# Start-up sequence reordered: gain and first input transposes, first weight-high copy moved to VectorE, and a dedicated second unit in the first FFN turn

A Trainium2 kernel in raw Bass, reviewed for correctness before it was run.

## The reference

~~~python
import jax, jax.numpy as jnp
from jax import lax
import numpy as np
D_MODEL = 2048
BATCH = 1
SEQ = 256
DEPTH = 1
N_HEADS_MLA = 8
Q_LORA = 512
KV_LORA = 256
MLA_NOPE = 128
MLA_ROPE = 64
MLA_V = 128
MLA_QK = MLA_NOPE + MLA_ROPE
DIL_GROUPS = ((128, 1), (512, 4), (2048, 16))
N_DIL_GROUPS = len(DIL_GROUPS)
N_HEADS_DIL = 8
DIL_HEAD = 128
DIL_ROT = DIL_HEAD // 4
ROPE_THETA = 500000.0
D_FF = 5632
PLE_DIM = 256
EPS = 1e-6
Q_BLOCK = 128
NEG = -1e30
OFF_CQ = 0
OFF_CKV = OFF_CQ + Q_LORA
OFF_KR = OFF_CKV + KV_LORA
OFF_DIL = OFF_KR + MLA_ROPE
DIL_QKV = N_DIL_GROUPS * 3 * N_HEADS_DIL * DIL_HEAD
OFF_GATE = OFF_DIL + DIL_QKV
N_BRANCH = 2
D_IN = OFF_GATE + N_BRANCH * D_MODEL
kernel_name = "hybrid_mla_dilated_gated_macaron"
def rmsnorm(x, g):
    xf = x.astype(jnp.float32)
    y = xf * lax.rsqrt(jnp.mean(xf * xf, axis=-1, keepdims=True) + EPS)
    return (y * g.astype(jnp.float32)).astype(x.dtype)
def rope(x, pos):
    rd = x.shape[-1]
    half = rd // 2
    inv = ROPE_THETA ** (-jnp.arange(half, dtype=jnp.float32) * 2.0 / rd)
    ang = pos.astype(jnp.float32)[..., None] * inv
    cos = jnp.cos(ang)[:, :, None, :]
    sin = jnp.sin(ang)[:, :, None, :]
    xf = x.astype(jnp.float32)
    x1, x2 = xf[..., :half], xf[..., half:]
    return jnp.concatenate([x1 * cos - x2 * sin, x2 * cos + x1 * sin], axis=-1).astype(x.dtype)
def swiglu(h, wg, wu, wd):
    return (jax.nn.silu(h @ wg) * (h @ wu)) @ wd
def causal_block_attention(q, k, v):
    B, S, H, Dq = q.shape
    nq = S // Q_BLOCK
    qb = q.reshape(B, nq, Q_BLOCK, H, Dq).transpose(1, 0, 2, 3, 4)
    starts = jnp.arange(nq, dtype=jnp.int32) * Q_BLOCK
    kpos = jnp.arange(S, dtype=jnp.int32)
    def one_block(args):
        qi, s0 = args
        sc = jnp.einsum('bqhd,bkhd->bhqk', qi, k).astype(jnp.float32)
        qpos = s0 + jnp.arange(Q_BLOCK, dtype=jnp.int32)
        mask = kpos[None, :] <= qpos[:, None]
        pr = jax.nn.softmax(jnp.where(mask[None, None], sc, NEG), axis=-1)
        return jnp.einsum('bhqk,bkhd->bqhd', pr.astype(v.dtype), v)
    out = lax.map(one_block, (qb, starts))
    return out.transpose(1, 0, 2, 3, 4).reshape(B, S, H, v.shape[-1])
def dilated_window_attention(q, k, v, dil, n):
    B, S, H, Dh = q.shape
    L = S // dil
    Lp = -(-L // n) * n
    nb = Lp // n
    def phase_major(t):
        t = t.reshape(B, L, dil, H, Dh).transpose(0, 2, 1, 3, 4)
        return jnp.pad(t, ((0, 0), (0, 0), (0, Lp - L), (0, 0), (0, 0)))
    def windows(t):
        t = jnp.pad(phase_major(t), ((0, 0), (0, 0), (n, 0), (0, 0), (0, 0)))
        t = t.reshape(B, dil, nb + 1, n, H, Dh)
        return jnp.concatenate([t[:, :, :-1], t[:, :, 1:]], axis=3)
    qb = phase_major(q).reshape(B, dil, nb, n, H, Dh)
    kw = windows(k)
    vw = windows(v)
    sc = jnp.einsum('brnqhc,brnkhc->brnhqk', qb, kw).astype(jnp.float32)
    i = jnp.arange(n)[:, None]
    j = jnp.arange(2 * n)[None, :]
    dist = i + n - j
    band = (dist >= 0) & (dist <= n)
    keyok = ((jnp.arange(nb)[:, None] - 1) * n + jnp.arange(2 * n)[None, :]) >= 0
    valid = (band[None] & keyok[:, None, :])[None, None, :, None]
    m = jnp.max(jnp.where(valid, sc, NEG), axis=-1)
    e = jnp.where(valid, jnp.exp(sc - m[..., None]), 0.0)
    l = jnp.sum(e, axis=-1)
    o = jnp.einsum('brnhqk,brnkhc->brnqhc', (e / l[..., None]).astype(v.dtype), vw)
    o = o.reshape(B, dil, Lp, H, Dh)[:, :, :L].transpose(0, 2, 1, 3, 4).reshape(B, S, H, Dh)
    def back(s):
        s = s.transpose(0, 1, 2, 4, 3).reshape(B, dil, Lp, H)[:, :, :L]
        return s.transpose(0, 2, 1, 3).reshape(B, S, H)
    return o, back(m), back(l)
def setup_inputs(seed: int = 0) -> dict:
    key = jax.random.key(seed)
    ks = jax.random.split(key, 32)
    f32 = jnp.float32
    def nrm(k, shape, fan):
        return jax.random.normal(k, shape, f32) * fan ** -0.5
    def gain(k, shape):
        return 1.0 + 0.1 * jax.random.normal(k, shape, f32)
    Dp = DEPTH
    return {
        "x": jax.random.normal(ks[0], (BATCH, SEQ, D_MODEL), f32),
        "p": jax.random.normal(ks[1], (DEPTH, BATCH, SEQ, PLE_DIM), f32),
        "positions": jnp.arange(SEQ, dtype=jnp.int32)[None, :]
        + jax.random.randint(ks[2], (BATCH, 1), 0, 4096, dtype=jnp.int32),
        "g_ffn1": gain(ks[3], (Dp, D_MODEL)),
        "w1_gate": nrm(ks[4], (Dp, D_MODEL, D_FF), D_MODEL),
        "w1_up": nrm(ks[5], (Dp, D_MODEL, D_FF), D_MODEL),
        "w1_down": nrm(ks[6], (Dp, D_FF, D_MODEL), D_FF),
        "g_mix": gain(ks[7], (Dp, D_MODEL)),
        "w_in": nrm(ks[8], (Dp, D_MODEL, D_IN), D_MODEL),
        "g_cq": gain(ks[9], (Dp, Q_LORA)),
        "w_uq": nrm(ks[10], (Dp, Q_LORA, N_HEADS_MLA * MLA_QK), Q_LORA),
        "g_ckv": gain(ks[11], (Dp, KV_LORA)),
        "w_ukv": nrm(ks[12], (Dp, KV_LORA, N_HEADS_MLA * (MLA_NOPE + MLA_V)), KV_LORA),
        "g_q_mla": gain(ks[13], (Dp, MLA_QK)),
        "g_k_mla": gain(ks[14], (Dp, MLA_QK)),
        "g_q_dil": gain(ks[15], (Dp, N_DIL_GROUPS, DIL_HEAD)),
        "g_k_dil": gain(ks[16], (Dp, N_DIL_GROUPS, DIL_HEAD)),
        "w_br_mla": nrm(ks[17], (Dp, N_HEADS_MLA * MLA_V, D_MODEL), N_HEADS_MLA * MLA_V),
        "w_br_dil": nrm(ks[18], (Dp, N_HEADS_DIL * DIL_HEAD, D_MODEL), N_HEADS_DIL * DIL_HEAD),
        "w_o": nrm(ks[19], (Dp, D_MODEL, D_MODEL), D_MODEL),
        "g_ffn2": gain(ks[20], (Dp, D_MODEL)),
        "w2_gate": nrm(ks[21], (Dp, D_MODEL, D_FF), D_MODEL),
        "w2_up": nrm(ks[22], (Dp, D_MODEL, D_FF), D_MODEL),
        "w2_down": nrm(ks[23], (Dp, D_FF, D_MODEL), D_FF),
        "g_ple": gain(ks[24], (Dp, D_MODEL)),
        "w_ple_gate": nrm(ks[25], (Dp, D_MODEL, D_MODEL), D_MODEL),
        "w_ple_proj": nrm(ks[26], (Dp, PLE_DIM, D_MODEL), PLE_DIM),
    }
def reference(x, p, positions, g_ffn1, w1_gate, w1_up, w1_down, g_mix, w_in, g_cq, w_uq,
              g_ckv, w_ukv, g_q_mla, g_k_mla, g_q_dil, g_k_dil, w_br_mla, w_br_dil, w_o,
              g_ffn2, w2_gate, w2_up, w2_down, g_ple, w_ple_gate, w_ple_proj):
    B, S, _ = x.shape
    scale_mla = MLA_QK ** -0.5
    scale_dil = DIL_HEAD ** -0.5
    for i in range(DEPTH):
        x = x + 0.5 * swiglu(rmsnorm(x, g_ffn1[i]), w1_gate[i], w1_up[i], w1_down[i])
        h = rmsnorm(x, g_mix[i])
        proj = h @ w_in[i]
        cq = rmsnorm(proj[..., OFF_CQ:OFF_CKV], g_cq[i])
        q = (cq @ w_uq[i]).reshape(B, S, N_HEADS_MLA, MLA_QK)
        ckv = rmsnorm(proj[..., OFF_CKV:OFF_KR], g_ckv[i])
        kv = (ckv @ w_ukv[i]).reshape(B, S, N_HEADS_MLA, MLA_NOPE + MLA_V)
        k_nope, v = kv[..., :MLA_NOPE], kv[..., MLA_NOPE:]
        k_rope = jnp.broadcast_to(proj[:, :, None, OFF_KR:OFF_DIL], (B, S, N_HEADS_MLA, MLA_ROPE))
        k = jnp.concatenate([k_nope, k_rope], axis=-1)
        q = rmsnorm(q, g_q_mla[i])
        k = rmsnorm(k, g_k_mla[i])
        q = jnp.concatenate([q[..., :MLA_NOPE], rope(q[..., MLA_NOPE:], positions)], axis=-1) * scale_mla
        k = jnp.concatenate([k[..., :MLA_NOPE], rope(k[..., MLA_NOPE:], positions)], axis=-1)
        o_mla = causal_block_attention(q, k, v).reshape(B, S, N_HEADS_MLA * MLA_V)
        dqkv = proj[..., OFF_DIL:OFF_GATE].reshape(B, S, N_DIL_GROUPS, 3, N_HEADS_DIL, DIL_HEAD)
        outs, ms, ls = [], [], []
        for g, (win, dil) in enumerate(DIL_GROUPS):
            qg = rmsnorm(dqkv[:, :, g, 0], g_q_dil[i, g])
            kg = rmsnorm(dqkv[:, :, g, 1], g_k_dil[i, g])
            vg = dqkv[:, :, g, 2]
            qg = jnp.concatenate([rope(qg[..., :DIL_ROT], positions), qg[..., DIL_ROT:]], axis=-1) * scale_dil
            kg = jnp.concatenate([rope(kg[..., :DIL_ROT], positions), kg[..., DIL_ROT:]], axis=-1)
            o, m, l = dilated_window_attention(qg, kg, vg, dil, win // dil)
            outs.append(o)
            ms.append(m)
            ls.append(l)
        m_all = jnp.stack(ms, axis=0)
        l_all = jnp.stack(ls, axis=0)
        wgt = l_all * jnp.exp(m_all - jnp.max(m_all, axis=0, keepdims=True))
        wgt = wgt / jnp.sum(wgt, axis=0, keepdims=True)
        o_dil = jnp.einsum('gbsh,gbshc->bshc', wgt.astype(x.dtype), jnp.stack(outs, axis=0))
        o_dil = o_dil.reshape(B, S, N_HEADS_DIL * DIL_HEAD)
        gates = jax.nn.sigmoid(proj[..., OFF_GATE:].reshape(B, S, N_BRANCH, D_MODEL))
        merged = gates[:, :, 0] * (o_mla @ w_br_mla[i]) + gates[:, :, 1] * (o_dil @ w_br_dil[i])
        x = x + merged @ w_o[i]
        x = x + 0.5 * swiglu(rmsnorm(x, g_ffn2[i]), w2_gate[i], w2_up[i], w2_down[i])
        ple_gate = jax.nn.sigmoid(rmsnorm(x, g_ple[i]) @ w_ple_gate[i])
        x = x + ple_gate * (p[i] @ w_ple_proj[i])
    return x
_drawn_inputs = setup_inputs
def setup_inputs(seed=0):
    import zlib
    import numpy as np
    out = dict(_drawn_inputs(seed))
    spreads = {}
    factors = {'g_cq': 6.361,
     'g_ckv': 4.235,
     'g_q_mla': 6.081,
     'g_k_mla': 6.695,
     'g_q_dil': 6.84,
     'g_k_dil': 7.211,
     'g_ple': 37.093,
     'g_ffn2': 3.411}
    for name, (base, spread) in spreads.items():
        noise = np.random.default_rng([zlib.crc32(name.encode()), seed]).standard_normal(out[name].shape)
        drawn = base * np.exp(spread * noise) if base else spread * noise
        out[name] = __import__('jax').numpy.asarray(drawn.astype(out[name].dtype))
    for name, factor in factors.items():
        out[name] = (out[name] * factor).astype(out[name].dtype)
    return out
~~~

## The kernel before

This version passed the check below.

Parts that the change does not touch are left out, as marked.

~~~python
from contextlib import ExitStack
import concourse.bass as bass
from concourse import mybir
ALU = mybir.AluOpType
ACT = mybir.ActivationFunctionType
AX_X = mybir.AxisListType.X
F32 = mybir.dt.float32
F32R = mybir.dt.float32r
BF16 = mybir.dt.bfloat16
I32 = mybir.dt.int32
U16 = mybir.dt.uint16
ds = bass.ds
P = 128
BANK = 512
SLOTS = 4
UNIT = 1024
EPS = 1e-6
PRIMED = 1
WARM = 6
ROUND = 1.5 * 2.0 ** 23
TWO_PI_1 = 6.28125
TWO_PI_2 = 0.0019340515136718750
TWO_PI_3 = 6.283185307179586 - TWO_PI_1 - TWO_PI_2
PI_DOWN = 3.1415925
# ... lines 25 to 36 left out
def hybrid_layer(nc, out, x, p, positions, g_ffn1, w1_gate, w1_up, w1_down, g_mix, w_in, g_cq, w_uq,
# ... lines 38 to 40 left out
    _, S, D = x.shape
    FF = w1_gate.shape[2]
    PLE = p.shape[3]
    LQ, LKV = g_cq.shape[1], g_ckv.shape[1]
    QK = g_q_mla.shape[1]
    GROUPS, HD = g_q_dil.shape[1:]
    NOPE = HD
    ROPE = QK - NOPE
    H = w_br_dil.shape[1] // HD
    ROT = HD // 4
    LAT = LQ + LKV + ROPE
    OFF_GATE = LAT + GROUPS * 3 * H * HD
    NF = inverse_frequencies.shape[1]
    T, KD, KF = S // P, D // P, FF // P
    HQ, HK = H * QK // 2, H * (NOPE + HD) // 2
    assert T == 2 and D == 2 * UNIT and H * HD == UNIT and NF == ROPE // 2 + ROT // 2
    SCALE_MLA, SCALE_DIL = QK ** -0.5, HD ** -0.5
    NG = LQ // P + LKV // P
    FFN_TURNS, FFN_BODY = FF // BANK, 2 * KD // 2
    MERGE_TURNS, MERGE_BODY = D // BANK, 2 * (KD // 2 + H // 2)
# ... lines 61 to 65 left out
    UNITS = sum(counts)
    DOWN_ORDER = (0, 1, 2, 11, 3, 4, 16, 5, 17, 6, 18, 7, 19, 8, 20, 9, 21, 10, 12, 13, 14, 15)
    DOWN_PAIRS = (11, 16, 17, 18, 19, 20, 21)
    LAST_FAST = 2 * DOWN_ORDER.index(DOWN_PAIRS[-1])
    OUT_PAIRS = (2, 4)
    OUT_ORDER = ((0, 1, 2, 3, 4, 5, 6, 7), (0, 1, 2, 4, 3, 5, 6, 7))
    V0_PAIRS = (4, 6)
    PLE_PAIRS = (2, 4, 6)
    EARLY_CHUNKS = 8
    assert sorted(DOWN_ORDER) == list(range(KF // 2))
    assert all(n % SLOTS == 0 for n in counts)
    with ExitStack() as ctx:
        def sem(name):
            return ctx.enter_context(nc.semaphore(name))
        def sb(name, shape, dt=F32):
            return ctx.enter_context(nc.sbuf_tensor(name, shape, dt))
        ps = ctx.enter_context(nc.psum_tensor("ps", [P, 8, BANK], F32))
# ... lines 83 to 97 left out
        KB = 1024
# ... lines 99 to 123 left out
        FH, FL = at("FH", 0, [P, 4, 3, P], F32R), at("FL", 6 * KB, [P, 4, 3, P], F32R)
        sums, ends = at("sums", 12 * KB, [P, 4, BANK]), at("ends", 20 * KB, [P, 4, BANK])
        TH, TL = at("TH", 28 * KB, [P, 4, BANK], F32R), at("TL", 36 * KB, [P, 4, BANK], F32R)
# ... lines 127 to 168 left out
        KEYS = [GROUPS * (t + 1) for t in range(T)]
# ... lines 170 to 189 left out
        TH_w = [at(f"TH_w{q}", 24 * KB * q, [P, 4, BANK], F32R) for q in range(len(OUT_PAIRS))]
        TL_w = [at(f"TL_w{q}", (8 + 24 * q) * KB, [P, 4, BANK], F32R) for q in range(len(OUT_PAIRS))]
        sums_w = at("sums_w", 16 * KB, [P, 4, BANK])
        whole_w, forms_w = at("whole_w", 32 * KB, [P, 2, 2, S]), at("forms_w", 40 * KB, [P, 4, 2, P])
        FH_w, FL_w = at("FH_w", 96 * KB, [P, 4, 2, P], F32R), at("FL_w", 84 * KB, [P, 4, 2, P], F32R)
        sgp = at("sgp", 0, [P, T, UNIT])
        planes_q = [at(f"planes_q{t}", (48 + 4 * t) * KB, [P, 2, UNIT], U16) for t in range(T)]
        planes_qT = [at(f"planes_qT{t}", (56 + 4 * t) * KB, [P, 2, KD // 2, P], U16) for t in range(T)]
        hQ = whole("hQ", 32 * KB, [P, KD // 2, 2, S])
        hQ_16 = hQ[:, :, :, :].bitcast(U16).rearrange("p k a (s b) -> p k a s b", b=2)
        TH_p, TL_p = at("TH_p", 64 * KB, [P, 4, BANK], F32R), at("TL_p", 72 * KB, [P, 4, BANK], F32R)
        sums_p, ends_p = at("sums_p", 80 * KB, [P, 4, BANK]), at("ends_p", 92 * KB, [P, 4, BANK])
        whole_p, forms_p = at("whole_p", 24 * KB, [P, len(PLE_PAIRS), 2, S]), at("forms_p", 30 * KB, [P, 4, len(PLE_PAIRS), P])
        FH_p, FL_p = (at(name, where * KB, [P, 4, len(PLE_PAIRS), P], F32R) for name, where in (("FH_p", 36), ("FL_p", 42)))
        p_tok = at("p_tok", 16 * KB, [P, T, PLE])
        pTh, pTl = at("pTh", 18 * KB, [P, PLE // P, S], F32R), at("pTl", 20 * KB, [P, PLE // P, S], F32R)
        raw_in = [sem(f"raw_in{j}") for j in range(SLOTS)]
        hi_ready, lo_ready = sem("hi_ready"), sem("lo_ready")
        unit_done, first_hi = sem("unit_done"), sem("first_hi")
        raw_first, x_first, x_in = sem("raw_first"), sem("x_first"), [sem(f"x_in{j}") for j in range(4)]
        ident_in, row1_in, rows_in, consts_in, gains_in, p_in = (
            sem(n) for n in ("ident_in", "row1_in", "rows_in", "consts_in", "gains_in", "p_in"))
        ones_ready, gains_turned, gcol_ready, angles_ready, tables_ready = (
            sem(n) for n in ("ones_ready", "gains_turned", "gcol_ready", "angles_ready", "tables_ready"))
        ss_ready, var_ready, dev_ready, inv_ready = (sem(n) for n in ("ss_ready", "var_ready", "dev_ready", "inv_ready"))
        turned, tr_hi, tr_lo = sem("turned"), sem("tr_hi"), sem("tr_lo")
        left_apart, left_in, left_raw = sem("left_apart"), sem("left_in"), sem("left_raw")
        right_apart, right_raw = sem("right_apart"), sem("right_raw")
        right_in = [sem(f"right_in{t}") for t in range(T)]
        sig_ready, am_ready, a_raw, ah_ready, a_ready = (
            sem(n) for n in ("sig_ready", "am_ready", "a_raw", "ah_ready", "a_ready"))
        forms_raw, forms_hi, forms_ready, sums_ready, TH_ready, TL_ready, fast_done, p1_out, g1_free, ends_ready, ups_out, a_forms_raw, a_forms_hi, a_forms_ready, g1_out = (
            sem(n) for n in ("forms_raw", "forms_hi", "forms_ready", "sums_ready", "TH_ready", "TL_ready", "fast_done",
                             "p1_out", "g1_free", "ends_ready", "ups_out", "a_forms_raw", "a_forms_hi", "a_forms_ready", "g1_out"))
        planes_ready, planes_in = sem("planes_ready"), sem("planes_in")
        res_ready = sem("res_ready")
        lat_tok, lat_ss, lat_var, lat_dev, lat_ready = (
# ... lines 227 to 261 left out
        FAST_TURNS, FAST_PAIRS = range(1, FFN_TURNS - 1), (1, 3, 5)
# ... lines 263 to 265 left out
        TURN_FASTS = len(FAST_TURNS) * len(FAST_PAIRS)
        FFN_FASTS = TURN_FASTS + 2 * len(DOWN_PAIRS)
        MERGE_PAIRS, GATES = (2, 4, 6), 2 * (KD // 2)
        V0_FASTS = FFN_FASTS + len(V0_PAIRS)
        OUT_FASTS = V0_FASTS + (MERGE_TURNS - 1) * len(MERGE_PAIRS)
        FASTS = OUT_FASTS + 2 * len(OUT_PAIRS)
        PLE_HALF = KD + PLE // P
# ... lines 273 to 302 left out
        CHUNK_HIGHS = (4, 5, 6, 8, 9, 10, 12, 13)
        LATE_FORMS, LATE_HIGHS, LATE_RESTS = (0, 6, 14), (2, 8, 16), (5, 10, 18)
# ... lines 305 to 312 left out
        X_TURNS = ((3, 1, 1, (2, 3)), (7, 6, 2, (4, 5)), (10, 9, 3, (6, 7)))
# ... lines 314 to 318 left out
        LAST = [(0, 0, BANK, 4), (0, BANK, UNIT, 5), (1, 0, BANK, 6), (1, BANK, BANK + S, 7), (1, BANK + S, UNIT, 0)]
        PAIRS = [r * KD // 2 + (NG // 2 if r >= 2 else 0) for r in range(4)]
        C_PAIRS = PAIRS[1] + KD // 2
# ... lines 322 to 325 left out
        def _(sp):
# ... lines 327 to 424 left out
            Q_COLS, K_COLS, V_COLS = (LAT + a * UNIT for a in range(3))
# ... lines 426 to 501 left out
            for t in range(T):
                sp.wait_ge(res_ready, PRIMED + 12 + t + 1)
                sp.dma_start(out[0, t * P:(t + 1) * P, 0:UNIT], res[:, t, 0:UNIT]).then_inc(out_done, 16)
            for n, (t, c0, c1, b) in enumerate(LAST):
                sp.wait_ge(out_ready, n + 1)
# ... lines 507 to 534 left out
        def _(pe):
# ... lines 536 to 543 left out
            def wide_unit(n, j, k, hi, lo, b0, width, K, second=None):
                pe.wait_ge(lo_ready, n + 1)
                for t in range(T):
                    if t and second:
                        second()
                    mm = wide_tile(j, t, k, hi, lo, b0, width, K)
                mm.then_inc(unit_done, 1)
            def square_unit(n, j, k, hi, lo, b0, K):
                pe.wait_ge(lo_ready, n + 1)
                s = j % SLOTS
                for t in range(T):
                    for kk in range(2):
# ... lines 556 to 560 left out
                        mm = pe.matmul(ps[:, b0 + t, :], xl, wh[:, s, c], start=False, stop=last)
                mm.then_inc(unit_done, 1)
            def first_unit():
                for k in range(2):
                    pe.wait_ge(tr_hi, k + 1)
                    if k == 0:
                        pe.wait_ge(first_hi, 1)
                    else:
                        pe.wait_ge(hi_ready, 1)
                    for a in (hTh, hTl):
                        if a is hTl:
                            pe.wait_ge(tr_lo, k + 1)
                        for t in range(T):
                            pe.matmul(ps[:, 4 + t, :], a[:, k, t * P:(t + 1) * P], wh[:, 0, k * BANK:(k + 1) * BANK],
                                      start=(k == 0 and a is hTh), stop=False)
                pe.wait_ge(x_in[0], 16)
                turn(res, (1,), 1)
                pe.wait_ge(lo_ready, 1)
                for k in range(2):
                    for t in range(T):
                        mm = pe.matmul(ps[:, 4 + t, :], hTh[:, k, t * P:(t + 1) * P], wl[:, 0, k * BANK:(k + 1) * BANK],
                                       start=False, stop=False)
                mm.then_inc(unit_done, 1)
            def turn_x(v):
                for u, step, quarter, pairs in X_TURNS:
                    if u == v:
                        pe.wait_ge(x_in[quarter], 16)
                        for p in pairs:
                            turn(res, (p,), p % 4)
            def turn(src, pairs, b0):
                for n, p in enumerate(pairs):
                    for s in range(2):
                        for t in range(T):
                            mm = pe.transpose(ps[:, b0 + n, s * S + t * P:s * S + (t + 1) * P],
                                              src[:, t, (2 * p + s) * P:(2 * p + s + 1) * P], ident[:, :])
                    mm.then_inc(turned, 1)
            LEFT, RIGHT = range(KD // 4), range(KD // 4, KD // 2)
            def entry(r, j):
                if j == 0 and r != 2:
                    pe.wait_ge(tr_lo, 2 * PAIRS[r] + KD // 2)
                if j == 2 and r < 3:
                    pe.wait_ge(res_ready, PRIMED + 4 * r)
                    turn(res, RIGHT, 4)
            def first_turn(u0):
                for v in range(FFN_BODY):
                    p = v // 2
                    turn_x(v)
                    if v == 14:
                        pe.wait_ge(rows_in, 16 * 7)
                        n = 3 * KD + NG + 2
                        pe.transpose(ps[:, 0, 0:n], grow_rest[:, :], ident[0:n, 0:n]).then_inc(gains_turned, 1)
                    if v == 0:
                        first_unit()
                    else:
                        pe.wait_ge(tr_lo, 2 * p + 2)
                        square_unit(u0 + v, v, 2 * p, hTh, hTl, 4 + 2 * (v % 2), KD)
                pe.wait_ge(gcol_ready, 2)
            def gate_up(u0, f):
                r = 2 * f
                if f == 0:
                    first_turn(u0)
                else:
                    for j in range(KD // 2):
                        entry(r, j)
                        pe.wait_ge(tr_lo, 2 * PAIRS[r] + 2 * j + 2)
                        square_unit(u0 + j, j, 2 * j, hTh, hTl, 0, KD)
                    for j in range(KD // 2):
                        square_unit(u0 + KD // 2 + j, j, 2 * j, hTh, hTl, 4, KD)
                for m in range(1, FFN_TURNS):
                    if m in FAST_TURNS:
                        fast_turn(u0, f, m)
                last_of_turns(u0, f)
            def last_of_turns(u0, f):
                m = FFN_TURNS - 1
                pe.wait_ge(g1_free, (f + 1) * len(FAST_TURNS))
                for j in range(FFN_BODY):
# ... lines 637 to 661 left out
            def fast_pair(n, j, p, hi, lo, forms, sum_hi, sum_lo, first, last, b0, c12, c21, b1, count):
# ... lines 663 to 673 left out
                T1, T3, T2, T4 = ((sum_hi[:, a, :], sum_lo[:, a, :]) for a in range(4))
                pe.wait_ge(lo_ready, n + 1)
                product(b0, block(kb, 0), weights(s, 1), False, False)
                product(b1, block(ka, 0), weights(s, 0), first, last).then_inc(unit_done, 1)
                pe.wait_ge(lo_ready, n + 2)
                product(c12, S4, weights(s1, 1), False, False).then_inc(unit_done, 1)
                pe.wait_ge(TL_ready, 2 * count + 1)
                product(b1 + 2, S3, T3, first, last)
                product(b1 + 3, S1, T1, first, last)
                pe.wait_ge(TL_ready, 2 * count + 2)
                product(b1 + 1, S2, T2, first, last)
                product(c21, block(kb, 1), T4, False, False).then_inc(fast_done, 1)
            def down(u0, hi, lo, K, r, ready, blocks):
                chunks = 0
# ... lines 688 to 721 left out
            def score(first, u, scores, bank):
# ... lines 723 to 725 left out
                for c, keys, parts in scores(h, t):
                    for m, (q, k) in enumerate(parts):
                        mm = pe.matmul(flat[:, bank * BANK + c:bank * BANK + c + keys], q, k,
                                       start=(m == 0), stop=(m == len(parts) - 1))
                mm.then_inc(score_done, 1)
            def attention(first, scores, values, n_keys, prob, pT, score_bank, turned_bank, out_bank, between):
                def output(u):
# ... lines 733 to 737 left out
                    for m in range(n):
                        mm = pe.matmul(ps[:, out_bank + u % 2, 0:P], values(h, t, m), pT[:, m * P:(m + 1) * P],
                                       start=(m == 0), stop=(m == n - 1))
                    mm.then_inc(pv_done, 1)
                for u, (h, t) in enumerate(items):
                    if u + 1 < len(items):
                        score(first, u + 1, scores, score_bank)
                    pe.wait_ge(prob_ready, first + u + 1)
                    if u:
                        pe.wait_ge(pT_ready, first + u)
                    for m in range(n_keys * (t + 1)):
                        mm = pe.transpose(flat[:, turned_bank * BANK + m * P:turned_bank * BANK + (m + 1) * P],
                                          prob[:, u % 2, m * P:(m + 1) * P], ident[:, :])
                    mm.then_inc(prob_turned, 1)
                    if u:
                        output(u - 1)
                    between(u)
                output(len(items) - 1)
            pe.wait_ge(ones_ready, 1)
            for _ in range(WARM):
                pe.matmul(ps[:, 3, 0:P], ones[:, :], ones[:, :], start=True, stop=True)
            pe.wait_ge(ident_in, 16)
            pe.wait_ge(x_first, 16)
            turn(res, LEFT[0:1], 0)
            pe.wait_ge(row1_in, 16)
            pe.transpose(ps[:, 2, 0:KD], grow_1[:, :], ident[0:KD, 0:KD]).then_inc(gains_turned, 1)
            for _ in range(WARM // 2):
                pe.matmul(ps[:, 3, 0:P], ones[:, :], ones[:, :], start=True, stop=True)
            gate_up(U_GU1, 0)
            pe.wait_ge(sig_ready, T * FFN_TURNS)
            down(U_DOWN1, aTh, aTl, KF, 1, a_ready, 0)
            for k in range(KD):
                entry(1, k)
                if k % 2 == 0:
                    pe.wait_ge(tr_lo, 2 * PAIRS[1] + k + 2)
                wide_unit(U_LAT + k, k, k, hTh, hTl, 0, LAT, KD)
            for k in range(KD):
                if k == 0:
                    pe.wait_ge(tr_lo, 2 * PAIRS[1] + KD)
                if k == 5:
                    pe.wait_ge(lat_ready, 1)
                    turn(c_tok, range(NG // 2), 0)
                if not fast_v0(k):
                    wide_unit(U_V0 + k, k, k, hTh, hTl, 4, UNIT, KD)
                elif k % 2 == 0:
                    q = V0_PAIRS.index(k // 2)
                    if q == 0:
                        pe.wait_ge(tr_lo, 2 * C_PAIRS + NG)
                        pe.wait_ge(v_forms_ready, 1)
                    forms = [(FH_v[:, a, q, :], FL_v[:, a, q, :]) for a in range(4)]
# ... lines 788 to 801 left out
            def turn_heads(heads):
                for h in heads:
# ... lines 804 to 806 left out
                    for t in range(T):
                        mm = pe.transpose(ps[:, b, S + t * P:S + (t + 1) * P], kv_tok[:, t, c0:c0 + NOPE], ident[:, :])
                    mm.then_inc(mla_turned, 1)
            def mla_scores(h, t):
                q0 = t * P
# ... lines 812 to 816 left out
            for k in range(KD):
                if k == 10:
# ... lines 819 to 821 left out
                    for a in (1, 0):
                        for h2 in range(H // 2):
                            for t in range(T):
                                c0 = (h2 % 2) * S + t * P
                                mm = pe.transpose(ps[:, 4 + 2 * a + h2 // 2, c0:c0 + P],
                                                  rh[:, t, a, 2 * h2:2 * h2 + 2, :].rearrange("p h c -> p (h c)"),
                                                  ident[:, :])
                        mm.then_inc(mla_turned, 1)
                if k == 12:
                    pe.wait_ge(rT_q, 1)
# ... lines 832 to 952 left out
            for h in range(2):
                if h:
                    pe.wait_ge(psig_ready, 2)
                for k in range(KD):
                    if h == 0:
                        entry(3, k)
                        if k % 2 == 0:
                            pe.wait_ge(tr_lo, 2 * PAIRS[3] + k + 2)
                        if k == 10:
                            pe.wait_ge(p_in, 16)
                            pe.wait_ge(tr_lo, 2 * PAIRS[3] + KD)
                            for t in range(T):
                                for c in range(PLE // P):
                                    mm = pe.transpose(ps[:, 5, c * S + t * P:c * S + (t + 1) * P],
                                                      p_tok[:, t, c * P:(c + 1) * P], ident[:, :])
                            mm.then_inc(p_turned, 1)
                    if fast_ple(j):
                        if k % 2 == 0:
# ... lines 971 to 977 left out
                    elif h and k == KD - 1:
                        pe.wait_ge(lo_ready, U_PLE + j + 1)
                        wide_tile(j, 0, k, hTh, hTl, 0, UNIT, KD).then_inc(half_done, 1)
                        wide_tile(j, 1, k, hTh, hTl, 0, UNIT, KD).then_inc(unit_done, 1)
                    else:
                        wide_unit(U_PLE + j, j, k, hTh, hTl, 0, UNIT, KD)
# ... lines 984 to 987 left out
                    pe.wait_ge(p_g1_free, 1)
                if h == 0:
                    for k in range(PLE // P):
                        wide_unit(U_PLE + j, j, k, pTh, pTl, 4, UNIT, PLE // P)
                        j += 1
            pe.wait_ge(lo_ready, UNITS)
            for t, c0, c1, b in LAST:
                if b < 4:
                    pe.wait_ge(p_ends, 1)
                o = ps[:, b, 0:c1 - c0]
                for k in range(PLE // P):
                    s, ph, pl = (j + k) % SLOTS, pTh[:, k, t * P:(t + 1) * P], pTl[:, k, t * P:(t + 1) * P]
                    for m, (a, w) in enumerate(((ph, wh), (ph, wl), (pl, wh))):
                        mm = pe.matmul(o, a, w[:, s, c0:c1], start=(k + m == 0),
                                       stop=(k == PLE // P - 1 and m == 2))
                mm.then_inc(last_done, 1)
        @block.scalar
        def _(act):
            act.dma_start(ident[:, :], identity).then_inc(ident_in, 16)
            act.dma_start(grow_1[:, :], g_ffn1[0].rearrange("(k p) -> k p", p=P)).then_inc(row1_in, 16)
            act.wait_ge(ones_ready, 1)
            act.activation(early[:, :], ones[:, 0:1], ACT.Copy)
            def split(n, j):
                first = isinstance(n, int) and n < SLOTS
                act.wait_ge(raw_in[j % SLOTS], ((n - j % SLOTS) * (16 // SLOTS) + 16) if not isinstance(n, int)
                            else 16 * (n // SLOTS + 1))
                if not first:
                    act.wait_ge(unit_done, n - (SLOTS - 1))
                act.activation(wh[:, j % SLOTS, :], raw[:, j % SLOTS, :], ACT.Copy).then_inc(hi_ready, 1)
            def ahead(n, j):
                split(n + SLOTS, j)
            def root(src, dst, ready, count, done):
                act.wait_ge(ready, count)
                act.activation(dst, src, ACT.Sqrt).then_inc(done, 1)
            def high(dst, g0, before, pairs, b0):
                for n, p in enumerate(pairs):
                    act.wait_ge(turned, turned_by_pe(before + p + 1))
                    for s in range(2):
                        k = 2 * p + s
                        act.activation(dst[:, k, :], ps[:, b0 + n, s * S:(s + 1) * S], ACT.Copy,
                                       scale=gcol[:, g0 + k:g0 + k + 1]).then_inc(tr_hi, 1)
            LEFT, RIGHT = range(KD // 4), range(KD // 4, KD // 2)
            def squares(r, half):
                for t in range(T):
                    if r == 0:
                        act.wait_ge(x_in[2 * half + 1], 16)
                        act.wait_ge(x_in[2 * half], 16)
                        act.wait_ge(x_first, 16)
                    else:
                        act.wait_ge(res_ready, PRIMED + 4 * (r - 1) + 2 * half + t + 1)
# ... lines 1038 to 1047 left out
            def right_turned(j):
# ... lines 1049 to 1054 left out
                if 4 <= j < 4 + KD // 4:
                    act.wait_ge(right_raw, T)
                    for k in (2 * j, 2 * j + 1):
                        act.activation(hTh[:, k, :], hQ[:, k - KD // 2, 1, :], ACT.Copy,
                                       scale=gcol[:, 3 * KD + k:3 * KD + k + 1]).then_inc(tr_hi, 1)
            def entry(r, j):
                if r == 0 and j in (8, 11):
# ... lines 1062 to 1073 left out
            def gate_up(u0, f):
                for n in range(FFN_TURNS * FFN_BODY):
# ... lines 1076 to 1084 left out
                    if m == 0:
                        entry(2 * f, v)
                        if f == 0 and v == 13:
                            act.wait_ge(gains_turned, 2)
                            act.activation(gcol[:, KD:], ps[:, 0, 0:3 * KD + NG + 2], ACT.Copy).then_inc(gcol_ready, 1)
                        if v == 12:
                            act.wait_ge(forms_raw, f + 1)
# ... lines 1092 to 1103 left out
                    else:
                        if v == KD // 2 - 1 and f + m:
                            act.wait_ge(unit_done, u0 + n + 1)
                            act.wait_ge(inv_ready, 2 * f + 1)
                            silu(f, m, [ps[:, 6 + t if m else t, :] for t in range(T)])
                        if f and m == 0 and v == FFN_BODY - 1:
                            act.wait_ge(unit_done, u0 + n + 1)
                            act.activation(ends[:, 2:4, :], ps[:, 4:6, :], ACT.Copy).then_inc(ups_out, 1)
                        if m and v == 1:
# ... lines 1113 to 1192 left out
            def left_high(r, p):
                act.wait_ge(left_raw, T * r)
                for k in (2 * p, 2 * p + 1):
                    act.activation(hTh[:, k, :], hR[:, k, 1, :], ACT.Copy,
                                   scale=gcol[:, r * KD + k:r * KD + k + 1]).then_inc(tr_hi, 1)
            def down(u0, K, r, last_turn, meanwhile=None):
                for half in range(2):
# ... lines 1200 to 1221 left out
            def v_tile(g, b0):
                act.wait_ge(unit_done, (U_V0, U_V1, U_V2)[g] + KD)
                for t, done in ((1, v_right), (0, v_left)) if g == GROUPS - 1 else ((0, v_left), (1, v_right)):
                    act.activation(vd[:, g, t * UNIT:t * UNIT + BANK], ps[:, b0 + 2 * t, :], ACT.Copy,
                                   scale=inv[:, t:t + 1]).then_inc(done, 1)
            def square_heads(t, src, step, width):
                a = 0 if src is q_tok else 1
# ... lines 1229 to 1239 left out
                last.then_inc(mla_sq, 1)
            def exp(first, u, prob, n_keys, scale):
                h, t = items[u]
                n = n_keys * (t + 1) * P
                act.wait_ge(masked, first + u + 1)
                act.activation(prob[:, u % 2, 0:n], prob[:, u % 2, 0:n], ACT.Exp, bias=s_bias[:, u:u + 1],
                               scale=scale, accum_out=s_sum[:, u:u + 1]).then_inc(exp_done, 1)
            def attention(first, prob, pT, oh, n_keys, scale, turned_bank, out_bank, between):
                def out_high(u):
                    h, t = items[u]
                    act.wait_ge(pv_done, first + u + 1)
                    act.activation(oh[:, h, t * P:(t + 1) * P], ps[:, out_bank + u % 2, 0:P], ACT.Copy)\
                       .then_inc(o_hi, 1)
                for u, (h, t) in enumerate(items):
                    between(u - 1)
                    n = n_keys * (t + 1) * P
                    act.wait_ge(prob_turned, first + u + 1)
                    if u:
                        act.wait_ge(pv_done, first + u)
                    act.activation(pT[:, 0:n], banks(turned_bank, n), ACT.Copy).then_inc(pT_ready, 1)
                    if u + 1 < len(items):
                        exp(first, u + 1, prob, n_keys, scale)
                    if u:
                        out_high(u - 1)
                out_high(len(items) - 1)
                between(len(items) - 1)
            act.wait_ge(raw_first, 16)
            act.activation(wh[:, 0, 0:BANK], raw[:, 0, 0:BANK], ACT.Copy).then_inc(first_hi, 1)
            act.wait_ge(gains_turned, 1)
            act.activation(gcol[:, 0:KD], ps[:, 2, 0:KD], ACT.Copy).then_inc(gcol_ready, 1)
            act.wait_ge(gcol_ready, 1)
            high(hTh, 0, 0, (0,), 0)
            act.wait_ge(raw_in[0], 16)
            act.activation(wh[:, 0, BANK:UNIT], raw[:, 0, BANK:UNIT], ACT.Copy).then_inc(hi_ready, 1)
            split(1, 1)
            high(hTh, 0, 0, (1,), 1)
            split(2, 2)
            split(3, 3)
            gate_up(U_GU1, 0)
            def tables(k):
                if k in (2, 4, 6, 8):
                    n = k // 2 - 1
                    act.wait_ge(angles_ready, n + 1)
                    act.activation((sin, cos)[n % 2][:, n // 2, :], turns[:, :], ACT.Sin).then_inc(tables_ready, 1)
            down(U_DOWN1, KF, 1, lambda k: last_a(0, k), tables)
            for k in range(KD):
                ahead(U_LAT + k, k)
                entry(1, k)
                if k == 13:
                    act.wait_ge(v_forms_raw, 1)
                    act.activation(FH_v[:, :, :, :], forms_v[:, :, :, :], ACT.Copy).then_inc(v_forms_hi, 1)
            act.wait_ge(inv_ready, 2)
            for t in range(T):
                act.activation(c_tok[:, t, :], banks(2 * t, LAT), ACT.Copy, scale=inv[:, t:t + 1]).then_inc(lat_tok, 1)
            act.wait_ge(lat_tok, T)
            for t in range(T):
# ... lines 1296 to 1299 left out
            for k in range(KD):
                if k == KD - 1:
                    for t, done in ((0, v_left), (1, v_right)):
                        act.wait_ge(v_sum, t + 1)
                        act.activation(vd[:, 0, t * UNIT:(t + 1) * UNIT].rearrange("p (c d) -> p c d", c=2),
                                       ends_v[:, :, :].rearrange("p (c t) d -> p t c d", t=T)[:, t, :, :], ACT.Copy,
                                       scale=inv[:, t:t + 1]).then_inc(done, 1)
                if k == 5:
                    high(cTh, 4 * KD, C_PAIRS, range(NG // 2), 0)
# ... lines 1309 to 1543 left out
        def _(dve):
# ... lines 1545 to 1565 left out
            LEFT, RIGHT = range(KD // 4), range(KD // 4, KD // 2)
# ... lines 1567 to 1734 left out
            def left_rest(r, p):
                dve.wait_ge(tr_hi, 2 * (PAIRS[r] + p) + 2)
                for k in (2 * p, 2 * p + 1):
                    dve.scalar_tensor_tensor(out=hTl[:, k, :], in0=hR[:, k, 1, :],
                                             scalar=gcol[:, r * KD + k:r * KD + k + 1], in1=hTh[:, k, :].bitcast(F32),
                                             op0=ALU.mult, op1=ALU.subtract).then_inc(tr_lo, 1)
            def down(u0, K, r, factor, last_turn, meanwhile=None):
                for half in range(2):
                    for k in range(K):
                        if k == K - 1:
                            dve.wait_ge(unit_done, u0 + half * K + K)
                            for t in range(T):
                                part = res[:, t, half * UNIT:(half + 1) * UNIT]
# ... lines 1748 to 1779 left out
            def v0_forms(step):
                if step == 0:
                    dve.wait_ge(tr_lo, 2 * PAIRS[1] + KD)
                    for q, p in enumerate(V0_PAIRS):
                        ins = dve.tensor_tensor(whole_v[:, q, :, :], hTh[:, 2 * p:2 * p + 2, :].bitcast(F32),
# ... lines 1785 to 1806 left out
            def v_tile(g, b0):
                dve.wait_ge(unit_done, (U_V0, U_V1, U_V2)[g] + KD)
                for t, done in ((1, v_right), (0, v_left)) if g == GROUPS - 1 else ((0, v_left), (1, v_right)):
                    dve.tensor_scalar(vd[:, g, t * UNIT + BANK:(t + 1) * UNIT], ps[:, b0 + 2 * t + 1, :], inv[:, t:t + 1],
                                      None, ALU.mult).then_inc(done, 1)
            def mask(first, u, prob, masks, n_keys, scale, bank):
                h, t = items[u]
                n = n_keys * (t + 1) * P
# ... lines 1815 to 1819 left out
                chain(dve.tensor_tensor_reduce(a, s, masks(t), 1.0, -3.0e38, ALU.add, ALU.max, s_max[:, u:u + 1]))
                dve.tensor_scalar(s_bias[:, u:u + 1], s_max[:, u:u + 1], -scale, None, ALU.mult).then_inc(masked, 1)
            def norm(first, u, prob, n_keys):
                h, t = items[u]
# ... lines 1824 to 1826 left out
                dve.tensor_scalar(prob[:, u % 2, 0:n], prob[:, u % 2, 0:n], s_inv[:, u:u + 1], None, ALU.mult)\
                   .then_inc(prob_ready, 1)
            def attention(first, prob, masks, ol, oh, n_keys, scale, score_bank, out_bank, between):
                def out_rest(u):
                    h, t = items[u]
                    dve.wait_ge(o_hi, first + u + 1)
                    dve.tensor_tensor(ol[:, h, t * P:(t + 1) * P], ps[:, out_bank + u % 2, 0:P],
                                      oh[:, h, t * P:(t + 1) * P].bitcast(F32), ALU.subtract).then_inc(o_lo, 1)
                for u in range(len(items)):
                    if u + 1 < len(items):
                        mask(first, u + 1, prob, masks, n_keys, scale, score_bank)
                    between(u - 1)
                    if u + 1 < len(items):
                        norm(first, u + 1, prob, n_keys)
                    if u >= 2:
                        out_rest(u - 2)
                out_rest(len(items) - 2)
                out_rest(len(items) - 1)
                between(len(items) - 1)
            rest(hTl, hTh, 0, 0, (0,), 0)
            split(0, 0)
            split(1, 1)
            rest(hTl, hTh, 0, 0, (1,), 1)
            split(2, 2)
            split(3, 3)
            gate_up(U_GU1, 0)
            def angles(k):
                if k == 0:
                    dve.wait_ge(consts_in, 16 * 2)
                    chain(dve.tensor_copy(pos_f[:, :], pos_i[:, :]))
                if k in (1, 3, 5, 7):
                    n = k // 2
                    t, quarter = n // 2, (n % 2) * 0.25
                    if n:
                        dve.wait_ge(angles_ready, n)
                    chain(dve.tensor_scalar(angle[:, :], freq[:, :], pos_f[:, t:t + 1], None, ALU.mult))
                    if n:
                        dve.wait_ge(tables_ready, n)
# ... lines 1865 to 1879 left out
            for k in range(KD):
                if k == KD - 1:
                    dve.wait_ge(unit_done, U_V0 + KD)
                    for t in range(T):
                        both = ends_v[:, :, :].rearrange("p (c t) d -> p t c d", t=T)[:, t, :, :]
# ... lines 1885 to 2029 left out
            FOLLOW_STEPS = 4 + T * 3
# ... lines 2031 to 2236 left out
_INS = ['x', 'p', 'positions', 'g_ffn1', 'w1_gate', 'w1_up', 'w1_down', 'g_mix', 'w_in', 'g_cq', 'w_uq',
        'g_ckv', 'w_ukv', 'g_q_mla', 'g_k_mla', 'g_q_dil', 'g_k_dil', 'w_br_mla', 'w_br_dil', 'w_o', 'g_ffn2',
        'w2_gate', 'w2_up', 'w2_down', 'g_ple', 'w_ple_gate', 'w_ple_proj']
def constants(np, bf16):
    P, NEG, THETA = 128, -1e30, 500000.0
# ... lines 2242 to 2256 left out
def kernel(**inputs):
# ... lines 2258 to 2264 left out
    aps = {name: nc.dram_tensor(f"in_{name}", a.shape, mybir.dt.from_np(a.dtype), kind="ExternalInput").ap()
           for name, a in arrays.items()}
    out = nc.dram_tensor("out_x", arrays["x"].shape, F32, kind="ExternalOutput").ap()
# ... lines 2268 to 2271 left out
~~~

## The change

The change shortens the path from the first DMA arrivals to the first real matmuls. The gain row is fetched and transposed first. The first two column blocks of `x` are then handed to ScalarE one at a time through the new `first_turned` semaphore, and VectorE takes over the first half of the first weight-high copy. A separate `second_unit` runs all products with the high weights before it waits for the low weights, so TensorE can begin unit 1 as soon as `hi_ready` reaches 2.

~~~diff
--- before.py
+++ after.py
@@ -204,9 +204,9 @@
         p_tok = at("p_tok", 16 * KB, [P, T, PLE])
         pTh, pTl = at("pTh", 18 * KB, [P, PLE // P, S], F32R), at("pTl", 20 * KB, [P, PLE // P, S], F32R)
         raw_in = [sem(f"raw_in{j}") for j in range(SLOTS)]
         hi_ready, lo_ready = sem("hi_ready"), sem("lo_ready")
-        unit_done, first_hi = sem("unit_done"), sem("first_hi")
+        unit_done, first_hi, first_turned = sem("unit_done"), sem("first_hi"), sem("first_turned")
         raw_first, x_first, x_in = sem("raw_first"), sem("x_first"), [sem(f"x_in{j}") for j in range(4)]
         ident_in, row1_in, rows_in, consts_in, gains_in, p_in = (
             sem(n) for n in ("ident_in", "row1_in", "rows_in", "consts_in", "gains_in", "p_in"))
         ones_ready, gains_turned, gcol_ready, angles_ready, tables_ready = (
@@ -612,10 +612,24 @@
                     if v == 0:
                         first_unit()
                     else:
                         pe.wait_ge(tr_lo, 2 * p + 2)
-                        square_unit(u0 + v, v, 2 * p, hTh, hTl, 4 + 2 * (v % 2), KD)
+                        if v == 1:
+                            second_unit()
+                        else:
+                            square_unit(u0 + v, v, 2 * p, hTh, hTl, 4 + 2 * (v % 2), KD)
                 pe.wait_ge(gcol_ready, 2)
+            def second_unit():
+                pe.wait_ge(hi_ready, 2)
+                for w, sides in ((wh, (hTh, hTl)), (wl, (hTh,))):
+                    if w is wl:
+                        pe.wait_ge(lo_ready, 2)
+                    for t in range(T):
+                        for k in range(2):
+                            for a in sides:
+                                mm = pe.matmul(ps[:, 6 + t, :], a[:, k, t * P:(t + 1) * P], w[:, 1, k * BANK:(k + 1) * BANK],
+                                               start=(k == 0 and w is wh and a is hTh), stop=False)
+                mm.then_inc(unit_done, 1)
             def gate_up(u0, f):
                 r = 2 * f
                 if f == 0:
                     first_turn(u0)
@@ -756,13 +770,16 @@
             pe.wait_ge(ones_ready, 1)
             for _ in range(WARM):
                 pe.matmul(ps[:, 3, 0:P], ones[:, :], ones[:, :], start=True, stop=True)
             pe.wait_ge(ident_in, 16)
-            pe.wait_ge(x_first, 16)
-            turn(res, LEFT[0:1], 0)
             pe.wait_ge(row1_in, 16)
             pe.transpose(ps[:, 2, 0:KD], grow_1[:, :], ident[0:KD, 0:KD]).then_inc(gains_turned, 1)
-            for _ in range(WARM // 2):
+            pe.wait_ge(x_first, 16)
+            for s, done in ((0, first_turned), (1, turned)):
+                for t in range(T):
+                    mm = pe.transpose(ps[:, 0, s * S + t * P:s * S + (t + 1) * P], res[:, t, s * P:(s + 1) * P], ident[:, :])
+                mm.then_inc(done, 1)
+            for _ in range(WARM // 3):
                 pe.matmul(ps[:, 3, 0:P], ones[:, :], ones[:, :], start=True, stop=True)
             gate_up(U_GU1, 0)
             pe.wait_ge(sig_ready, T * FFN_TURNS)
             down(U_DOWN1, aTh, aTl, KF, 1, a_ready, 0)
@@ -1002,10 +1019,10 @@
                                        stop=(k == PLE // P - 1 and m == 2))
                 mm.then_inc(last_done, 1)
         @block.scalar
         def _(act):
+            act.dma_start(grow_1[:, :], g_ffn1[0].rearrange("(k p) -> k p", p=P)).then_inc(row1_in, 16)
             act.dma_start(ident[:, :], identity).then_inc(ident_in, 16)
-            act.dma_start(grow_1[:, :], g_ffn1[0].rearrange("(k p) -> k p", p=P)).then_inc(row1_in, 16)
             act.wait_ge(ones_ready, 1)
             act.activation(early[:, :], ones[:, 0:1], ACT.Copy)
             def split(n, j):
                 first = isinstance(n, int) and n < SLOTS
@@ -1262,14 +1279,14 @@
                     if u:
                         out_high(u - 1)
                 out_high(len(items) - 1)
                 between(len(items) - 1)
-            act.wait_ge(raw_first, 16)
-            act.activation(wh[:, 0, 0:BANK], raw[:, 0, 0:BANK], ACT.Copy).then_inc(first_hi, 1)
             act.wait_ge(gains_turned, 1)
             act.activation(gcol[:, 0:KD], ps[:, 2, 0:KD], ACT.Copy).then_inc(gcol_ready, 1)
             act.wait_ge(gcol_ready, 1)
-            high(hTh, 0, 0, (0,), 0)
+            for s, done in ((0, first_turned), (1, turned)):
+                act.wait_ge(done, 1)
+                act.activation(hTh[:, s, :], ps[:, 0, s * S:(s + 1) * S], ACT.Copy, scale=gcol[:, s:s + 1]).then_inc(tr_hi, 1)
             act.wait_ge(raw_in[0], 16)
             act.activation(wh[:, 0, BANK:UNIT], raw[:, 0, BANK:UNIT], ACT.Copy).then_inc(hi_ready, 1)
             split(1, 1)
             high(hTh, 0, 0, (1,), 1)
@@ -1842,9 +1859,15 @@
                         out_rest(u - 2)
                 out_rest(len(items) - 2)
                 out_rest(len(items) - 1)
                 between(len(items) - 1)
-            rest(hTl, hTh, 0, 0, (0,), 0)
+            dve.wait_ge(raw_first, 16)
+            dve.tensor_copy(wh[:, 0, 0:BANK], raw[:, 0, 0:BANK]).then_inc(first_hi, 1)
+            for k in range(2):
+                dve.wait_ge(tr_hi, k + 1)
+                dve.scalar_tensor_tensor(out=hTl[:, k, :], in0=ps[:, 0, k * S:(k + 1) * S], scalar=gcol[:, k:k + 1],
+                                         in1=hTh[:, k, :].bitcast(F32), op0=ALU.mult, op1=ALU.subtract).then_inc(tr_lo, 1)
+            dve.wait_ge(first_hi, 1)
             split(0, 0)
             split(1, 1)
             rest(hTl, hTh, 0, 0, (1,), 1)
             split(2, 2)
~~~

## The check

The check is the build for the chip, then a run in the instruction-level simulator with its race detector on. The run must end, and the outputs must be finite and agree with the reference within bounds. The ways it can end:

A. it passes
B. a data race: two accesses to the same memory (SBUF, PSUM or DRAM) that nothing orders, a PSUM bank conflict among them
C. a semaphore race: a wait that different increments can meet, or an increment or clear that is not ordered with a wait and can change what the wait sees
D. deadlock or hang: instructions wait on each other for ever, whether the build finds the cycle, the simulator stops, or the run times out
E. NaN or inf turns up in an output or on the way
F. wrong values: finite, but they differ from the reference by more than the check allows
G. a read of memory that was never written or still holds another tile's data, or an access out of bounds
H. the build refuses the kernel: no space, an operand or instruction that the hardware rules do not allow, or a check of the builder such as low-precision accumulation
I. the chip stops the program with an error

## The review, before the run

**Least trusted place: PSUM bank 0 during the split first transpose.** `ps` is `[P, 8, BANK]` in fp32 with BANK = 512, so one index is one 2 KiB bank. With S = 256, block s=0 fills columns 0..255 and block s=1 fills columns 256..511. Both lie in bank 0 and cover all 128 partitions.

Before, `turn(res, LEFT[0:1], 0)` raised `turned` once, after all four transposes. ScalarE therefore touched the bank only after TensorE had left it.

Now TensorE raises `first_turned` after the two s=0 transposes and goes straight on to the two s=1 transposes into `ps[:, 0, s * S + t * P:...]`. ScalarE does `act.wait_ge(done, 1)` on `first_turned` and reads `ps[:, 0, 0:S]`. Nothing orders that read against the s=1 writes; `turned` is waited on only before the second activation.

The byte ranges are disjoint, but the bank and all four quadrants are the same. The Trainium skill's PSUM page says a TensorE write and a ScalarE access to one bank × quadrant collide even at disjoint columns.

The overlap is likely in time as well as in ordering. The gains no longer wait for `x_first`, so `gcol` can be ready before `x` lands, leaving ScalarE parked on `first_turned` when TensorE starts s=1.

VectorE adds a second exposure. Its k=0 instruction waits only for `tr_hi` ≥ 1 and reads `ps[:, 0, 0:S]`. That is unordered with TensorE's s=1 writes, and with ScalarE's s=1 read of the same bank.

The shown code elsewhere keeps such hand-offs on separate banks. `turn` signals once per pair, and each pair is one bank. `v_tile` gives ScalarE bank `b0 + 2 * t` and VectorE `b0 + 2 * t + 1`. `LAST` puts its two 256-column pieces in banks 7 and 0. No line closes the gap here.

**Checked and found safe**
- `turned` still totals one for pair 0, so later `turned_by_pe` counts do not move. `first_turned` has one increment and one wait.
- `tr_hi` and `tr_lo` still get two increments each for pair 0. `first_unit` waits k+1, and unit 1 waits `tr_lo` ≥ 2.
- `gcol[:, 0:KD]`: ScalarE waits on its own `gcol_ready`. VectorE is ordered behind it through `tr_hi`.
- Bank 2: the gain transpose precedes `gains_turned`. Its reuse by pair 2 comes after waits on `tr_hi`, which follow the gain copy.
- `wh[:, 0, 0:BANK]`: VectorE writes it after `raw_first`, and TensorE waits for `first_hi`. The added `dve.wait_ge(first_hi, 1)` covers VectorE's own read in `split(0, 0)`. ScalarE writes only the other half.
- `raw` slot 0: VectorE waits for `raw_first` itself. ScalarE waits for `raw_in[0]` for the second half.
- `second_unit`: `hi_ready` reaches 2 from the half copy plus `split(1, 1)`, and `lo_ready` 2 follows. Banks 6 and 7 match the old `4 + 2 * (v % 2)` at v=1, and slot 1 is right. Each bank gets one `start`, on k=0, `hTh`, `wh`. The products are hi·hi, lo·hi and hi·lo. `unit_done` rises once, on the last matmul.
- Python scope: `second_unit` is defined before `gate_up` calls `first_turn`.
- Deadlock: ScalarE now waits for the gains, which need only `ones_ready`, `ident_in` and `row1_in`. VectorE waits for a DMA. No cycle appears.
- Warm-up matmuls in bank 3 have no reader before pair 3 overwrites it.

**Smaller doubts.** The copy of `raw` to `wh` now rounds to the high format on VectorE. The low part is still the remainder against the stored value, so the numerics should hold. One more semaphore is unlikely to exceed those available.

Chances: A 0.19, B 0.72, C 0.02, D 0.01, E 0.01, F 0.02, G 0.01, H 0.01, I 0.01.

Forecast: B

## The result

The version failed with a data race.

~~~text
PsumBankConflict: PSUM bank conflict (core 0): Activation READ(ps) and the earlier PE WRITE(ps) both use PSUM bank 0, partitions 0-31, and nothing orders them: the earlier instruction is PE instruction #11 and engine Activation is only synchronized with PE instructions through #9. Two engines may not access one 2048-byte PSUM bank within the same 32-partition quadrant at the same time, reads included and whether or not their bytes overlap (here partitions 0-127 on PE and 0-127 on Activation): the bank is one single-ported RAM per partition and the hardware does not arbitrate. On trn2 the NEFF runs to completion and NRT reports TRAINIUM_NC_ERROR_TYPE_PSUM_COLLISION (NRT_EXEC_COMPLETED_WITH_ERR, code 1004), a colliding read can return corrupted data and a colliding Activation or DVE write is mostly dropped; measured for every pairing of a PE write, an Activation read or write and a DVE read or write in one block, clean across quadrants and across banks. Order the two with a semaphore wait, or put them on different banks. (neuron-cc's scheduler fences such pairs, in a pass concourse does not run; Tile serializes the accesses to each PSUM bank.)
Prior Instruction I-2269 :  PE Matmult out=[dt.float32@ps_set+384:[[4096, 128], [1, 128]]] in=[dt.float32@ident_set:[[128, 128], [1, 128]], dt.float32@res_49_set+2176:[[4096, 128], [1, 128]]] start_tensor_calc=True stop_tensor_calc=True is_transpose=True tile_size=(128, 128) tile_position=(0, 0)  update:S[turned]++1
Current Instruction I-13766 : ACT Activation wait:S[first_turned]>=1 out=[dt.float32r@hT_50_set:[[8192, 128], [1, 256]]] in=[dt.float32@ps_set:[[4096, 128], [1, 256]], 0, dt.float32@gcol_set:[[72, 128], [1, 1]], 0] func=ActivationFunctionType.Copy  update:S[tr_hi]++1
~~~

## The repair

A later version passed the same check. Against the failing version:

~~~diff
--- before.py
+++ after.py
@@ -770,19 +770,19 @@
             pe.wait_ge(ones_ready, 1)
             for _ in range(WARM):
                 pe.matmul(ps[:, 3, 0:P], ones[:, :], ones[:, :], start=True, stop=True)
             pe.wait_ge(ident_in, 16)
             pe.wait_ge(row1_in, 16)
             pe.transpose(ps[:, 2, 0:KD], grow_1[:, :], ident[0:KD, 0:KD]).then_inc(gains_turned, 1)
             pe.wait_ge(x_first, 16)
             for s, done in ((0, first_turned), (1, turned)):
                 for t in range(T):
-                    mm = pe.transpose(ps[:, 0, s * S + t * P:s * S + (t + 1) * P], res[:, t, s * P:(s + 1) * P], ident[:, :])
+                    mm = pe.transpose(ps[:, s, t * P:(t + 1) * P], res[:, t, s * P:(s + 1) * P], ident[:, :])
                 mm.then_inc(done, 1)
             for _ in range(WARM // 3):
                 pe.matmul(ps[:, 3, 0:P], ones[:, :], ones[:, :], start=True, stop=True)
             gate_up(U_GU1, 0)
             pe.wait_ge(sig_ready, T * FFN_TURNS)
             down(U_DOWN1, aTh, aTl, KF, 1, a_ready, 0)
             for k in range(KD):
                 entry(1, k)
                 if k % 2 == 0:
@@ -1279,19 +1279,19 @@
                     if u:
                         out_high(u - 1)
                 out_high(len(items) - 1)
                 between(len(items) - 1)
             act.wait_ge(gains_turned, 1)
             act.activation(gcol[:, 0:KD], ps[:, 2, 0:KD], ACT.Copy).then_inc(gcol_ready, 1)
             act.wait_ge(gcol_ready, 1)
             for s, done in ((0, first_turned), (1, turned)):
                 act.wait_ge(done, 1)
-                act.activation(hTh[:, s, :], ps[:, 0, s * S:(s + 1) * S], ACT.Copy, scale=gcol[:, s:s + 1]).then_inc(tr_hi, 1)
+                act.activation(hTh[:, s, :], ps[:, s, 0:S], ACT.Copy, scale=gcol[:, s:s + 1]).then_inc(tr_hi, 1)
             act.wait_ge(raw_in[0], 16)
             act.activation(wh[:, 0, BANK:UNIT], raw[:, 0, BANK:UNIT], ACT.Copy).then_inc(hi_ready, 1)
             split(1, 1)
             high(hTh, 0, 0, (1,), 1)
             split(2, 2)
             split(3, 3)
             gate_up(U_GU1, 0)
             def tables(k):
                 if k in (2, 4, 6, 8):
@@ -1858,19 +1858,19 @@
                     if u >= 2:
                         out_rest(u - 2)
                 out_rest(len(items) - 2)
                 out_rest(len(items) - 1)
                 between(len(items) - 1)
             dve.wait_ge(raw_first, 16)
             dve.tensor_copy(wh[:, 0, 0:BANK], raw[:, 0, 0:BANK]).then_inc(first_hi, 1)
             for k in range(2):
                 dve.wait_ge(tr_hi, k + 1)
-                dve.scalar_tensor_tensor(out=hTl[:, k, :], in0=ps[:, 0, k * S:(k + 1) * S], scalar=gcol[:, k:k + 1],
+                dve.scalar_tensor_tensor(out=hTl[:, k, :], in0=ps[:, k, 0:S], scalar=gcol[:, k:k + 1],
                                          in1=hTh[:, k, :].bitcast(F32), op0=ALU.mult, op1=ALU.subtract).then_inc(tr_lo, 1)
             dve.wait_ge(first_hi, 1)
             split(0, 0)
             split(1, 1)
             rest(hTl, hTh, 0, 0, (1,), 1)
             split(2, 2)
             split(3, 3)
             gate_up(U_GU1, 0)
             def angles(k):
~~~

## Which parts matter

Each of these was run through the same check:

- only the part of the repair at lines 779 to 779 (from `mm = pe.transpose(ps[:, 0, s * S + t * P:s * S + (t + 1) * P], res[:, `) of the failing version: read memory that it had not written, or went out of bounds ("RuntimeError: Attempt to read data for psum tensor ps (id: 1) accessed memory that's uninitialized")
- only the part of the repair at lines 1288 to 1288 (from `act.activation(hTh[:, s, :], ps[:, 0, s * S:(s + 1) * S], ACT.Copy, sc`) of the failing version: failed with a data race, as before
- only the part of the repair at lines 1867 to 1867 (from `dve.scalar_tensor_tensor(out=hTl[:, k, :], in0=ps[:, 0, k * S:(k + 1) `) of the failing version: failed with a data race, as before
- the repair without its part at lines 779 to 779 (from `mm = pe.transpose(ps[:, 0, s * S + t * P:s * S + (t + 1) * P], res[:, `) of the failing version: failed with a data race, as before
- the repair without its part at lines 1288 to 1288 (from `act.activation(hTh[:, s, :], ps[:, 0, s * S:(s + 1) * S], ACT.Copy, sc`) of the failing version: read memory that it had not written, or went out of bounds ("RuntimeError: Attempt to read data for psum tensor ps (id: 1) accessed memory that's uninitialized")
- the repair without its part at lines 1867 to 1867 (from `dve.scalar_tensor_tensor(out=hTl[:, k, :], in0=ps[:, 0, k * S:(k + 1) `) of the failing version: read memory that it had not written, or went out of bounds ("RuntimeError: Attempt to read data for psum tensor ps (id: 1) accessed memory that's uninitialized")

## Why

The fault is a hand-off split finer than the PSUM bank that carries it. `ps` is `[P, 8, BANK]` in fp32 with `BANK = 512`, so its second index is one 2048-byte bank. S is 256, the reference's `SEQ`, which makes T == 2 with P = 128. In

`mm = pe.transpose(ps[:, 0, s * S + t * P:s * S + (t + 1) * P], ...)`

s=0 fills columns 0..255 of bank 0 and s=1 fills columns 256..511 of the same bank. Both use all 128 partitions.

The order of events in the failing version is as follows.

1. TensorE runs the two s=0 transposes, and the second raises `first_turned`.
2. TensorE goes straight on to the two s=1 transposes. Only the last of these raises `turned`.
3. ScalarE passes `act.wait_ge(done, 1)` with `done` = `first_turned` and reads `ps[:, 0, 0:S]`. Its wait on `turned` comes only after that activation.

Nothing therefore orders step 3 against the s=1 writes.

The message fits this exactly. The prior write has output offset 384 = 256 + 128, which is s=1, t=1. Its input offset 2176 = 2048 + 128 is the same pair of indices in `res`, and it updates `turned`. The current read starts at offset 0, is 256 wide, and waits for `first_turned`.

The instruction numbers fit as well, counting from one and leaving waits out. The six `WARM` matmuls come first and the gain transpose is #7. The s=0 transposes are #8 and #9, and the s=1 transposes are #10 and #11. ScalarE is "only synchronized with PE instructions through #9", which is the `first_turned` transpose.

By the code, bank 0 had two further unordered pairs. VectorE's k=0 read waits only for `tr_hi` ≥ 1. It is thus unordered with TensorE's s=1 writes and with ScalarE's s=1 read. The message names neither, and no run isolates them.

**The repair.** Line 779 puts block s in bank s, with `ps[:, s, t * P:(t + 1) * P]`. TensorE's s=1 writes then go to bank 1 while ScalarE and VectorE read bank 0. This removes the conflict itself, and the early hand-off stays.

Lines 1288 and 1867 make the two readers follow the data to `ps[:, s, 0:S]` and `ps[:, k, 0:S]`. By the code, their separate banks also part VectorE's k=0 read from ScalarE's s=1 read.

The part runs agree with this split.
- Leaving out line 779 still races, and so does either reader line alone.
- Line 779 alone ends in an uninitialised PSUM read, because the readers still look for block 1 in columns 256..511 of bank 0, which nothing has written by then.
- Leaving out either reader line ends the same way.

So line 779 removes the reported race, and the other two lines are needed to keep the addresses right.

Bank 1 is free for this use. Its next writer in the code is `turn(res, (1,), 1)` in `first_unit`. That comes after TensorE's waits for `tr_hi` 2 and `tr_lo` 2, which follow ScalarE's and VectorE's reads of block 1.

The rest of the change has nothing to do with the failure: `second_unit`, the swapped DMAs, the gain transpose moved ahead of `x_first`, the weight copy moved to VectorE and the shorter warm-up. The passing version keeps all of it.

Raising only `turned` after all four transposes and waiting for it before both reads would order TensorE against the readers within one bank. It would give up the early start and leave the ScalarE–VectorE read pair to be ordered; not run.

## On a chip

Yes, if the accesses overlap in time: the Trainium skill's PSUM page reports that a TensorE write and a ScalarE read of one bank and quadrant, disjoint columns included, raise a collision with status 1004 and can return wrong data. The tool message says the same for trn2. Whether the two overlap here is not shown: a sign of it is that TensorE issues the s=1 transposes directly after the one that raises `first_turned`, but no chip run of this kernel is shown.

## The review in hindsight

The review named the fault, the letter and the two instructions that the tool later reported. The deciding step was turning indices into banks: "Both lie in bank 0 and cover all 128 partitions." It then asked what `first_turned` covers and found that "`turned` is waited on only before the second activation."

It did not stop at disjoint byte ranges, which would have cleared the code under an address-only view. It also found the VectorE exposure that the message does not mention.

The remark that the overlap is "likely in time" was not needed for the forecast. The message turns on missing order: ScalarE synchronised through #9 against a write at #11. The lines it listed as safe match the repaired version, which keeps all of those parts and passes.

## What to carry to other kernels

When one semaphore signal over a PSUM tile is split into several so that a consumer can start early, work out the bank of each piece. Within a 32-partition quadrant, disjoint columns of one 2 KiB bank are still one resource for two engines, and reads count as well. Give each separately signalled piece its own bank, or keep the wait until the producer has left the bank. Either way, check also that readers on different engines, and earlier and later users, of one bank and quadrant are ordered against each other. When a piece moves to another bank, move every reader with it, or a reader will address columns that do not hold that piece.
